# A change to a kernel

A Trainium2 kernel in raw Bass. Each change is traced through the code before it is run; then its result is given, and at the end why.

## The inputs

From the reference program:

~~~python
D_MODEL = 1024
BATCH = 1
SEQ = 512
DEPTH = 2
GRID_W = 64
CTX_LEN = 256
N_MIXERS = 2
N_CONV_LAYERS = (DEPTH + 1) // 2
N_ATTN_LAYERS = DEPTH // 2
CONV_WIDTH = 31
HEAD_DIM = 64
N_HEADS = D_MODEL // HEAD_DIM
N_KV_HEADS = N_HEADS // 4
GQA_GROUP = N_HEADS // N_KV_HEADS
QKV_DIM = (N_HEADS + 2 * N_KV_HEADS) * HEAD_DIM
WINDOW = 128
BLOCK = 128
ROPE_BASE = 10000.0
D_FF = 2816
FFN_CONV_WIDTH = 3
EPS = 1e-6
NEG = -1e30
DEPTH_2 = 1
MEM_LEN = 256
RMS_EPS = 1e-6
F_GROUPS = 8
F_GROUP_DIM = 64
F_WIDTH = F_GROUPS * F_GROUP_DIM
MLA_HEADS = 8
QK_NOPE_DIM = 64
QK_ROPE_DIM = 32
V_HEAD_DIM = 64
Q_LORA_RANK = 384
KV_LORA_RANK = 256
ROPE_THETA = 10000.0
Q_BLOCK = 128
MLA_OUT = MLA_HEADS * V_HEAD_DIM
MIX_WIDTH = F_WIDTH + MLA_OUT
IN_WIDTH = F_WIDTH + Q_LORA_RANK + KV_LORA_RANK + QK_ROPE_DIM
IN_SPLITS = (F_WIDTH, F_WIDTH + Q_LORA_RANK, F_WIDTH + Q_LORA_RANK + KV_LORA_RANK)
MEM_HEADS = 4
MEM_HEAD_DIM = D_MODEL // MEM_HEADS
N_EXPERTS = 16
CAPACITY_FACTOR = 2
def setup_inputs(seed=0):
    out = dict(first_inputs(seed))
    for name, value in second_inputs(seed + 1).items():
        if name != "x":
            out[name + "_2"] = value
    return out
def setup_inputs(seed=0):
    import zlib
    import numpy as np
    out = dict(_drawn_inputs(seed))
    spreads = {}
    factors = {'norm1_g': 3.033,
     'conv_b_pw1': 7.6,
     'conv_b_dw': 4.733,
     'conv_ln_g': 2.764,
     'conv_ln_b': 7.015,
     'conv_b_pw2': 5.133,
     'attn_sink': 64.0,
     'ffn_b_dw': 3.63,
     'g_mix_2': 4.56,
     'g_q_lat_2': 8.0,
     'g_kv_lat_2': 8.0,
     'g_mem_q_2': 8.0,
     'g_mem_kv_2': 8.0,
     'g_ffn_2': 4.058,
     'g_final_2': 8.017}
    for name, (base, spread) in spreads.items():
        noise = np.random.default_rng([zlib.crc32(name.encode()), seed]).standard_normal(out[name].shape)
        drawn = base * np.exp(spread * noise) if base else spread * noise
        out[name] = jnp.asarray(drawn.astype(out[name].dtype))
    for name, factor in factors.items():
        out[name] = (out[name] * factor).astype(out[name].dtype)
    return out
~~~

## The kernel

This version passes the check below. Parts that the changes do not touch are left out, as marked.

~~~python
import collections
import math
from contextlib import contextmanager
import numpy as np
import concourse.bass as bass
from concourse import mybir
F32 = mybir.dt.float32
F32R = mybir.dt.float32r
I32 = mybir.dt.int32
ACT = mybir.ActivationFunctionType
ALU = mybir.AluOpType
AX = mybir.AxisListType
P = 128
D = 1024
KD = D // P
HALF_K = KD // 2
LAT, CTX = 512, 256
# ... lines 18 to 30 left out
BLOCK = 128
# ... lines 32 to 69 left out
class Program:
    def __init__(self, nc, dram):
# ... lines 72 to 83 left out
        self.expert_landed = [nc_sem(f"expert_landed{i}") for i in range(N_SLOTS)]
# ... lines 85 to 90 left out
        at = self.small_end
# ... lines 92 to 96 left out
        self.SPARE = self.at("RAWPARTS", [P, RAWS, SLOT], F32R, at)
# ... lines 98 to 131 left out
    def region(self, start, end):
        return Region(self, start, end)
# ... lines 134 to 145 left out
    def prm(self, name, index=0, n=1):
# ... lines 147 to 153 left out
        self.prog, self.at_, self.end = prog, (start + 31) // 32 * 32, end
    def take(self, name, shape, dtype=F32):
        t = self.prog.at(f"{name}_{self.prog.stage_no}", shape, dtype, self.at_)
        self.at_ += (4 * math.prod(shape[1:]) + 31) // 32 * 32
        assert self.at_ <= self.end, (name, self.at_ - self.end)
        return t
# ... lines 160 to 185 left out
    slot = (g.base + s) % RAWS
# ... lines 187 to 194 left out
    at = g.base + s + SPLITS
# ... lines 196 to 207 left out
    at = g.base + s + SPLITS
# ... lines 209 to 227 left out
def multiply(prog, pe, g, i, s, xh, xl, segments, psum_free, before=0, ready=None):
# ... lines 229 to 242 left out
def multiply_all(prog, pe, g, xh, xl, segments, psum_free, ready, wait=lambda i, s: None, before=0):
# ... lines 244 to 265 left out
def multiply_first(prog, pe, g, xh, xl, segments, psum_free, ready, wait=lambda i, s: None, before=0):
# ... lines 267 to 282 left out
    prog.first_ring = prog.at("ADAW_0", [P, ADA_RING, 4 * 512], F32, prog.arena + 45536)
# ... lines 284 to 307 left out
LATER_RING = 3
# ... lines 309 to 313 left out
class Ada:
    def __init__(self, prog, first, end, ring, rows, products=None, turned_at=None, sem=None, landed=None, begun=0):
        self.prog, self.first, self.rounds, self.begun = prog, first, end - first, begun
# ... lines 317 to 326 left out
        slot = (n - self.begun) % self.n_slots
# ... lines 328 to 350 left out
        at = 32 * (self.first + i)
# ... lines 352 to 365 left out
        prog = self.prog
# ... lines 367 to 390 left out
    at = 0
# ... lines 392 to 397 left out
    at = 0
# ... lines 399 to 418 left out
    def __init__(self, prog, gain, shift, segments, reg=None):
        self.prog, self.gain, self.shift, self.segments = prog, gain, shift, segments
        self.tok = tok = segments[-1][1]
        self.out_hi, self.out_lo = prog.XNH, prog.XNL
        reg = reg or prog.region(prog.tmp, prog.top)
# ... lines 424 to 487 left out
        self.prog, self.sq, self.total = prog, squares, total
        prog.squares = total
# ... lines 490 to 504 left out
    reg = prog.region(prog.arena, prog.arena + 12 * tok)
# ... lines 506 to 535 left out
def conv_tap(prog, dve, steps, chunk, tap, others=0):
# ... lines 537 to 544 left out
def gated_convolution(prog, g, before):
    with prog.block("pw1") as block:
        before = before(prog.region(prog.arena, prog.arena + 26624))
        reg = prog.region(prog.arena, prog.top)
        V = prog.V = reg.take("V", [P, KD, VROOM])
        C = prog.C = reg.take("C", [P, DVE_CHUNKS, CLEN])
        prog.convolved = lambda k: C[:, k, :] if k < DVE_CHUNKS else V[:, k, 0:CLEN]
# ... lines 552 to 559 left out
        psum_free, sigmoid, gated, padded = prog.sem("psum_free"), prog.sem("sigmoid"), prog.sem("gated"), prog.sem("pad")
# ... lines 561 to 564 left out
        ring = prog.at("ADAW_2", [P, LATER_RING, 4 * 512], F32, prog.small_end + 2 * 24576)
# ... lines 566 to 574 left out
        def _(sp):
            def shift_chunk(c):
                sp.wait_ge(gated, 2 + DVE_CHUNKS + c + 1)
# ... lines 578 to 601 left out
        def _(act):
# ... lines 603 to 610 left out
            def step(i, s):
# ... lines 612 to 615 left out
                act.wait_ge(gated, 2 * i + s // 2 + 1)
# ... lines 617 to 625 left out
            def shift_chunk(c):
                act.wait_ge(gated, 2 + DVE_CHUNKS + c + 1)
# ... lines 628 to 645 left out
        def _(dve):
            dve.nop().then_inc(gated, 2)
# ... lines 648 to 657 left out
            def step(i, s):
# ... lines 659 to 666 left out
                ins.then_inc(gated, 1)
            taps = [Steps(dve, sem) for sem in tap_done]
            def work(spots):
                for c, tap in spots:
                    if tap == 0:
                        dve.wait_ge(gated, 2 + c + 1)
# ... lines 673 to 692 left out
        def _(pe):
            def wait(i, s):
                if s % 2 == 0:
                    pe.wait_ge(gated, 2 * i + s // 2 + 1)
# ... lines 697 to 707 left out
            def convolve(c):
                pe.wait_ge(diag, c + 1)
                if c == 1:
                    pe.wait_ge(gated, 2 + g.n // 2)
# ... lines 712 to 740 left out
            pe.wait_ge(gated, 2 + g.n // 2 - 1)
# ... lines 742 to 753 left out
        self.prog = prog
        reg = prog.region(prog.arena + 58464, prog.arena + 71392)
        self.tmp = reg.take("TMP", [P, 2, TOK])
        self.full = reg.take("FULL", [P, 2, TOK])
        reg = prog.region(prog.arena + 79584, prog.top)
# ... lines 759 to 945 left out
def conv_ffn(prog, ups, downs, layer, segments, gate, before, follow=None, totals=None):
# ... lines 947 to 949 left out
        reg = prog.region(prog.arena, prog.tmp)
# ... lines 951 to 958 left out
        after = follow and follow(psum_free, 2 * per)
# ... lines 960 to 1105 left out
def window_qkv(prog, g, before):
    with prog.block("qkv") as block:
        reg = prog.region(prog.arena, prog.top)
# ... lines 1109 to 1113 left out
        prog.MASKS = reg.take("MASKS", [P, 2, 5 * BLOCK])
# ... lines 1115 to 1117 left out
        behind = prog.region(late.at_, late.end)
        ring = late.take("ADAW", [P, LATER_RING, 4 * 512])
# ... lines 1120 to 1249 left out
def window_attention(prog, reg, psum_free, kept, loaded, roped, sined, ada):
    NB = LAT // BLOCK
    STEPS = HEADS // 2 * NB
    BUFS, AT = 3, 8
    T = reg.take("T", [P, BUFS, 2, AT + 5 * BLOCK])
    PT = reg.take("PT", [P, 2, 5, 2, BLOCK])
    stats = reg.take("STATS", [P, BUFS, 2, 4])
# ... lines 1257 to 1277 left out
    def sink(pool, n):
# ... lines 1279 to 1281 left out
        pool.tensor_copy(T[:, n % BUFS, :, AT - 1], nsink[:, 2 * t:2 * t + 2]).then_inc(sunk, 1)
# ... lines 1283 to 1361 left out
    def maxima(dve, n):
        dve.wait_ge(scored, n + 1)
        mask = prog.MASKS[:, 0 if n % NB == 0 else 1, 0:width(n)]
        for h in range(2):
            head = 2 * (n // NB) + h
            dve.tensor_tensor_reduce(T[:, n % BUFS, h, AT:AT + width(n)], PS[:, h, CTX:CTX + width(n)], mask,
                                     1.0, nsink[:, head:head + 1], ALU.add, ALU.min,
                                     stats[:, n % BUFS, h, 0:1]).then_inc(maxed, 1)
    def rest_on_vector(dve, behind_second):
        def normalise(n):
            for h in range(2):
                dve.wait_ge(exped, 2 * n + h + 1)
                dve.reciprocal(stats[:, n % BUFS, h, 2:3], stats[:, n % BUFS, h, 1:2]).then_inc(inverted, 1)
            for h in range(2):
                p = T[:, n % BUFS, h, AT:AT + width(n)]
                dve.wait_ge(inverted, 2 * n + h + 1)
                dve.tensor_scalar(p, p, stats[:, n % BUFS, h, 2:3], None, ALU.mult).then_inc(normed, 1)
# ... lines 1379 to 1393 left out
    def on_scalar(act, behind_second):
        def exponentials(n):
            act.wait_ge(sunk, n + 1)
            for h in range(2):
                p = T[:, n % BUFS, h, AT - 1:AT + width(n)]
                act.wait_ge(maxed, 2 * n + h + 1)
                act.activation(p, p, ACT.Exp, bias=stats[:, n % BUFS, h, 0:1], scale=-1.0,
                               accum_out=stats[:, n % BUFS, h, 1:2]).then_inc(exped, 1)
# ... lines 1402 to 1426 left out
EXPERTS, CAPACITY = 16, 64
# ... lines 1428 to 1430 left out
def mixing_input(prog, w_in, q_up, kv_up, psum_free, base):
    reg = prog.mix = prog.region(prog.arena, prog.top)
# ... lines 1433 to 1438 left out
    prog.mix_end = reg.at_
# ... lines 1440 to 1456 left out
    GROUP_DFT, RSTD = early.take("GROUPDFT", [P, 2, P]), early.take("RSTD", [P, LAT])
    sq = prog.region(prog.mix_end + 14 * LAT * 4, prog.top)
    SQX, SUMX = sq.take("SQX", [P, 2, 2, LAT]), sq.take("SUMX", [P, 2, LAT])
    WF = prog.region(prog.arena + 16384 + 8192 + 4096, prog.top).take("WF", [P, 4, P])
    xn = prog.region(prog.small_end + 24576, prog.small_end + 3 * 24576)
    PT, EO = xn.take("PTF", [P, 4, 2, 4 * P]), xn.take("EO", [P, 4, 2, 4 * P])
# ... lines 1463 to 1474 left out
    stats, first_root, second = prog.sem("stats"), prog.sem("first_root"), prog.sem("second")
# ... lines 1476 to 1500 left out
    X, XNH, XNL = prog.X, prog.XNH, prog.XNL
# ... lines 1502 to 1506 left out
    def chunk_on_scalar(act, k):
# ... lines 1508 to 1514 left out
        act.activation(SQX[:, k % 2, 1, :], X[:, k, 0:LAT], ACT.Square, scale=final[:, k, :]).then_inc(x_squared, 1)
# ... lines 1516 to 1518 left out
    def low_and_sums(dve, k):
# ... lines 1520 to 1522 left out
        if k >= 1:
# ... lines 1524 to 1526 left out
            dve.tensor_tensor(SUMX[:], SQX[:, 0, :, :] if k == 1 else SUMX[:], SQX[:, k % 2, :, :], ALU.add).then_inc(x_summed, 1)
# ... lines 1528 to 1540 left out
    def on_tensor(pe):
# ... lines 1542 to 1586 left out
        def sum_squares():
# ... lines 1588 to 1590 left out
            last.then_inc(stats, 1)
# ... lines 1592 to 1631 left out
    def on_scalar(act):
# ... lines 1633 to 1638 left out
        def keep_fourier(f):
            act.wait_ge(f_made, f + 1)
            t, half = f // 2, f % 2
# ... lines 1642 to 1647 left out
        for v, (g, u) in enumerate(units_of):
# ... lines 1649 to 1651 left out
            if v == 0:
                act.wait_ge(stats, 1)
# ... lines 1654 to 1656 left out
            if v == 2:
                act.wait_ge(wide, 1)
                act.activation(RSTD[:], upper(1), ACT.Copy).then_inc(rstd_kept, 1)
# ... lines 1660 to 1698 left out
    def on_vector(dve):
# ... lines 1700 to 1762 left out
        def keep_input(v):
            to, by = dest(v)
            dve.wait_ge(prog.unit_done, w_in.base + v + 1)
            dve.scalar_tensor_tensor(to, PS[:, v % 4, 0:LAT], by, RSTD[:], ALU.mult, ALU.mult).then_inc(psum_free, 1)
# ... lines 1767 to 1805 left out
def latent_attention(prog):
    with prog.block("mla") as block:
        reg = prog.region(prog.mix_end, prog.top)
# ... lines 1809 to 1813 left out
        T, PT = (T0, T1), (PT0, PT1)
# ... lines 1815 to 2002 left out
def memory_inputs(prog, gemms):
    with prog.block("mem_in") as block:
        reg = prog.region(prog.arena, prog.top)
        QM, KM = reg.take("QM", [P, KD, LAT]), reg.take("KM", [P, KD, CTX])
        VF, VT = reg.take("VF", [P, 2, CTX]), reg.take("VT", [P, KD, CTX // P, P])
        NB, RING, DIMS = LAT // BLOCK, 4, MEM_DIM // P
        STEPS = MEM_HEADS * NB
        T, PT, ZEROS = reg.take("T", [P, RING, CTX]), reg.take("PT", [P, 2, CTX]), reg.take("ZEROS", [P, CTX])
        stats = reg.take("STATS", [P, RING, 4])
# ... lines 2012 to 2020 left out
        units_of = [(n, g, u) for n, g in enumerate(order) for u in range(g.n)]
# ... lines 2022 to 2043 left out
        def _(pe):
# ... lines 2045 to 2061 left out
            def transposes(n):
# ... lines 2063 to 2067 left out
                for c in range(CTX // P):
                    last = pe.transpose(upper(2 + n % 2)[:, c * P:(c + 1) * P], T[:, n % RING, c * P:(c + 1) * P], prog.IDENT[:])
# ... lines 2070 to 2085 left out
            for v, (n, g, u) in enumerate(units_of):
# ... lines 2087 to 2115 left out
        def _(act):
            def square_memory(k):
                act.activation(SQM[:, k, :], memory(prog.X, k), ACT.Square).then_inc(squared_m, 1)
            def exponentials(n):
                act.wait_ge(least, n + 1)
                act.activation(T[:, n % RING, :], T[:, n % RING, :], ACT.Exp, bias=stats[:, n % RING, 0:1], scale=-1.0,
                               accum_out=stats[:, n % RING, 1:2]).then_inc(exped, 1)
            prog.use_table_of(act, ACT.Sqrt)
            for v, (n, g, u) in enumerate(units_of):
# ... lines 2125 to 2168 left out
        def _(dve):
            def gather(acc, sq, k, done, ready):
                dve.wait_ge(ready, k + 1)
                if k >= 2:
                    dve.wait_ge(done, k - 1)
                dve.tensor_tensor(acc[:], sq[:, 0, :] if k == 1 else acc[:], sq[:, k, :], ALU.add).then_inc(done, 1)
            dve.memset(ZEROS[:], 0.0).then_inc(zeroed, 1)
            def minima(n):
# ... lines 2177 to 2179 left out
                dve.tensor_tensor_reduce(T[:, n % RING, :], upper(n % 2)[:, 0:CTX], ZEROS[:], 1.0, 3e38, ALU.add, ALU.min,
                                         stats[:, n % RING, 0:1]).then_inc(least, 1)
            def normalise(n):
                dve.wait_ge(exped, n + 1)
                dve.reciprocal(stats[:, n % RING, 2:3], stats[:, n % RING, 1:2]).then_inc(sums_inverted, 1)
                dve.wait_ge(sums_inverted, n + 1)
                dve.tensor_scalar(T[:, n % RING, :], T[:, n % RING, :], stats[:, n % RING, 2:3], None, ALU.mult).then_inc(normed, 1)
# ... lines 2187 to 2194 left out
            for v, (n, g, u) in enumerate(units_of):
                if 2 <= v <= KD:
                    gather(ACC, SQ, v - 1, gathered, squared)
# ... lines 2198 to 2201 left out
                if v == 0:
                    for k in range(1, KD):
                        gather(ACCM, SQM, k, gathered_m, squared_m)
# ... lines 2205 to 2231 left out
                    minima(1)
                    normalise(0)
            for n in range(STEPS):
                if n + 1 < STEPS:
                    normalise(n + 1)
                if n + 2 < STEPS:
                    minima(n + 2)
# ... lines 2239 to 2248 stand in the diff
def gather_spots():
    spots = {(GROUP * (grp - 1) + 3 * k // KD, 3 * k % KD): (grp, k) for grp in range(2, GROUPS) for k in range(KD)}
    spots.update({(1 + k // 4, 2 * (k % 4)): (1, k) for k in range(KD)})
    return spots
def ring_slots(units):
    slots, before, use = [], [], []
    last, count = {}, collections.Counter()
    for g in range(units):
        if g < N_SLOTS:
            slot = FIRST_UNITS[g]
        else:
            slot = min((s for s in last if s not in ONE_USE), key=last.get)
# ... lines 2261 to 2266 left out
class Moe:
    def __init__(self, prog):
        at = prog.small_end + 24576
        self.XS = prog.at("XS", [P, KEPT_ROWS, KD, CAPACITY], F32, at)
        half = GROUP * KD * CAPACITY * 4
        self.spare = at + 2 * half + 2 * UNIT * 4
        ring = prog.small_end + 3 * 24576
        self.spare_end = ring - UNIT * 4
        self.HTH = prog.at("HTH", [P, LAT // P, D], F32R, ring)
        self.HTL = prog.at("HTL", [P, LAT // P, D], F32R, ring + 16384)
        self.S = prog.at("SLOTS", [P, LAT // P, KEPT_ROWS * CAPACITY], F32R, ring + 32768)
        self.slots_at = ring + 32768
        kept = prog.region(self.slots_at + 16384, prog.top)
        self.RANKS = kept.take("RANKS", [P, LAT], F32R)
        self.PICK = kept.take("PICKR", [P, EXPERTS], F32R)
        self.GATE_HI = kept.take("GATEHI", [P, LAT], F32R)
        self.GATE_LO = kept.take("GATELO", [P, LAT], F32R)
        self.SLOT_T = kept.take("SLOTT", [P, LAT // P, EXPERTS])
        self.IOTA = kept.take("IOTA", [P, CAPACITY])
        self.scratch = kept.at_
        self.scratch_end = (prog.top - (EARLY - 1) * UNIT * 4) // 64 * 64
# ... lines 2288 to 2294 stand in the diff
        self.half += [lambda c: prog.X[:, 2 * c:2 * c + 2, LAT:TOK]]
        self.half += [lambda c, t=t: t[:, c * 512:(c + 1) * 512] for t in others]
        self.slots, self.before, self.use = ring_slots(UNITS)
def memory_output(prog, g):
    moe = prog.moe
    with prog.block("router") as block:
# ... lines 2301 to 2309 stand in the diff
        squared, summed, meant = prog.sem("squared"), prog.sem("summed"), prog.sem("meant")
        root, inverted, step = prog.sem("root"), prog.sem("inverted"), prog.sem("step")
        logitsT, logits_kept, logits = prog.sem("logitsT"), prog.sem("logits_kept"), prog.sem("logits")
        exped, probs, rows, rows_kept = (prog.sem(n) for n in ("exped", "probs", "rows", "rows_kept"))
        turned, scaled, hT_hi, hT_lo = (prog.sem(n) for n in ("turned", "scaled", "hT_hi", "hT_lo"))
        slots, slot_turned, gate_hi = (prog.sem(n) for n in ("slots", "sturned", "gate_hi"))
        PS, E = prog.PS, slice(0, EXPERTS)
        upper = lambda slot: PS[:, slot, 512:1024]
        gain = prog.prm3("g_ffn", 2)
        blocks_of = [(t, h) for t in range(NT) for h in range(2)]
        spot = lambda n: PS[:, 2 + n // 2 % 2, n % 2 * 512:n % 2 * 512 + 512]
        @block.sync
        def _(sp):
            sp.dma_start(moe.R[:], prog.dram["router"]).then_inc(landed, 16)
            sp.dma_start(moe.IOTA[:], prog.dram["iota"]).then_inc(landed, 16)
            for u in range(g.n):
                load_ahead(prog, sp, g, u // 4, u % 4)
            for u, slot in enumerate(FIRST_UNITS):
                if slot < EARLY:
# ... lines 2329 to 2339 stand in the diff
            def score(k):
                pe.wait_ge(psum_free, 4 + k + 1)
                if k == 0:
                    pe.wait_ge(gained, 1)
                last = pe.matmul(upper(0), RG[:, k, :], X[:, k, 0:LAT], start=(k == 0), stop=(k == KD - 1))
                if k == KD - 1:
                    last.then_inc(logitsT, 1)
            def turn(n):
                if n >= 4:
                    pe.wait_ge(scaled, n - 3)
                t, h = blocks_of[n]
                for k in range(4):
                    last = pe.transpose(spot(n)[:, k * P:(k + 1) * P], X[:, 4 * h + k, t * P:(t + 1) * P], prog.IDENT[:])
                last.then_inc(turned, 1)
# ... lines 2354 to 2360 left out
            for t in range(NT):
                last = pe.matmul(upper(1)[:, t:t + 1], SUMX[:, t * P:(t + 1) * P], prog.ONES[:, 0:1], start=True, stop=True)
            last.then_inc(meant, 1)
            pe.wait_ge(logits_kept, 1)
            for t in range(NT):
                last = pe.transpose(PS[:, 0, t * EXPERTS:(t + 1) * EXPERTS], LT[E, t * P:(t + 1) * P], prog.IDENT[E, E])
            last.then_inc(logits, 1)
            turn(0)
            turn(1)
            pe.wait_ge(probs, 1)
            for t in range(NT):
                last = pe.transpose(PS[E, 1, t * P:(t + 1) * P], L[:, t, :], prog.IDENT[:])
            last.then_inc(rows, 1)
            for n in range(2, len(blocks_of)):
                turn(n)
            idle_products(prog, pe, 1, 45)
            pe.wait_ge(slots, 1)
            for t in range(NT):
                last = pe.transpose(PS[:, 0, t * EXPERTS:(t + 1) * EXPERTS], WORK[E, t * P:(t + 1) * P], prog.IDENT[E, E])
# ... lines 2380 to 2382 left out
        def _(act):
            def keep_turned(n):
# ... lines 2385 to 2388 left out
                act.activation(T[:, n % 2, :], spot(n), ACT.Copy, scale=RSTD[:, t:t + 1]).then_inc(scaled, 1)
                act.wait_ge(scaled, n + 1)
                act.activation(HTH[:, t, h * 512:(h + 1) * 512], T[:, n % 2, :], ACT.Copy).then_inc(hT_hi, 1)
            prog.use_table_of(act, ACT.Sqrt)
            for u in range(g.n):
# ... lines 2394 to 2397 left out
                act.activation(SQX[:, u % 2, :], X[:, u, 0:LAT], ACT.Square).then_inc(squared, 1)
            act.wait_ge(logitsT, 1)
            act.activation(LT[E, :], PS[E, 0, 512:1024], ACT.Copy).then_inc(logits_kept, 1)
            act.wait_ge(meant, 1)
            act.activation(RSTD[:], upper(1)[:, 0:NT], ACT.Sqrt, bias=prog.EPSC[:, 0:1]).then_inc(root, 1)
            prog.use_table_of(act, ACT.Exp)
            act.wait_ge(step, 3)
            act.activation(L[:], L[:], ACT.Exp).then_inc(exped, 1)
# ... lines 2406 to 2408 left out
            act.activation(WORK[E, :], PS[E, 1, 0:LAT], ACT.Copy).then_inc(rows_kept, 1)
            for n in range(1, len(blocks_of)):
                keep_turned(n)
            act.activation(moe.PICK[E, :], prog.IDENT[E, E], ACT.Copy)
            act.activation(moe.GATE_HI[E, :], PS[E, 1, 0:LAT], ACT.Copy).then_inc(gate_hi, 1)
            act.wait_ge(slot_turned, 1)
            act.activation(moe.SLOT_T[:].rearrange("p a b -> p (a b)"), PS[:, 0, 0:NT * EXPERTS], ACT.Copy)
        @block.gpsimd
        def _(pool):
            for n, (t, h) in enumerate(blocks_of):
                pool.wait_ge(hT_hi, n + 1)
                to = slice(h * 512, (h + 1) * 512)
                pool.tensor_tensor(HTL[:, t, to], T[:, n % 2, :], f32(HTH[:, t, to]), ALU.subtract).then_inc(hT_lo, 1)
        @block.vector
        def _(dve):
# ... lines 2424 to 2427 left out
            def add_square(k):
# ... lines 2429 to 2431 left out
                dve.tensor_tensor(SUMX[:], SQX[:, 0, :] if k == 1 else SUMX[:], SQX[:, k % 2, :], ALU.add).then_inc(summed, 1)
            dve.wait_ge(landed, 32)
            dve.tensor_tensor(RG[:, :, E], RG[:, :, E], gain[:, :, 0:1].to_broadcast([P, KD, EXPERTS]), ALU.mult).then_inc(gained, 1)
# ... lines 2435 to 2442 left out
            dve.reciprocal(RSTD[:], RSTD[:]).then_inc(inverted, 1)
            dve.wait_ge(inverted, 1)
            dve.wait_ge(logits, 1)
            pl = PS[:, 0, 0:NT * EXPERTS].rearrange("p (t e) -> p t e", e=EXPERTS)
            wide = lambda s: s.unsqueeze(2).to_broadcast([P, NT, EXPERTS])
            then(dve.tensor_tensor(L[:], pl, wide(RSTD[:]), ALU.mult))
            then(dve.reduce_max(stats[:, 0, :], L[:], AX.X))
            then(dve.tensor_tensor(L[:], L[:], wide(stats[:, 0, :]), ALU.subtract))
            dve.wait_ge(exped, 1)
            then(dve.reduce_sum(stats[:, 0, :], L[:], AX.X))
            then(dve.reciprocal(stats[:, 1, :], stats[:, 0, :]))
            dve.tensor_tensor(L[:], L[:], wide(stats[:, 1, :]), ALU.mult).then_inc(probs, 1)
            dve.wait_ge(rows_kept, 1)
            for _ in range(CAPACITY // 8):
                then(dve.max(TOP[E, :], WORK[E, :]))
                then(dve.match_replace(WORK[E, :], TOP[E, :], WORK[E, :], -1.0))
            then(dve.tensor_scalar(SEL[E, :], WORK[E, :], 0.0, None, ALU.is_lt))
            then(dve.tensor_tensor_scan(RANK[E, :], SEL[E, :], SEL[E, :], 0.0, ALU.add, ALU.max))
            dve.tensor_tensor(WORK[E, :], RANK[E, :], SEL[E, :], ALU.mult).then_inc(slots, 1)
            dve.tensor_tensor(moe.RANKS[E, :], RANK[E, :], SEL[E, :], ALU.mult)
            dve.wait_ge(gate_hi, 1)
            dve.tensor_tensor(moe.GATE_LO[E, :], PS[E, 1, 0:LAT], f32(moe.GATE_HI[E, :]), ALU.subtract)
PART = 4
# ... lines 2466 to 2471 stand in the diff
    return 0 if e == 0 else 2 * PART + ROUND * (e - 1)
def first_down(e):
    return 3 * PART + ROUND * e if e < LAST_E else 2 * PART + ROUND * e
def load_unit(prog, sp, g):
    moe = prog.moe
    slot, src = moe.slots[g], prog.dram["experts"][g]
    if len(moe.whole[slot].shape) == 3:
        src = src.rearrange("p (a b) -> p a b", b=TOK - LAT)
    sp.dma_start(moe.whole[slot], src).then_inc(prog.expert_landed[slot], 16)
def experts(prog, last_gain, out):
    moe = prog.moe
    with prog.block("moe") as block:
        reg = prog.region(moe.scratch, moe.scratch_end)
        YH, YL = reg.take("YH", [P, 512], F32R), reg.take("YL", [P, 512], F32R)
        ST = reg.take("ST", [P, 2, LAT], F32R)
        A, B = reg.take("A", [P, 512]), reg.take("B", [P, 512])
        spare = prog.region(moe.spare, moe.spare_end)
        HT = spare.take("HT", [P, HALF_K, 2, CAPACITY])
        SIL = spare.take("SIL", [P, HALF_K, 2, CAPACITY])
        prod, gate = spare.take("PROD", [P, LAT]), spare.take("GATE", [P, 2])
        XS, X, NT = moe.XS, prog.X, LAT // P
        gain = prog.prm3("g_ffn", 2)
        one_hot, gathered = prog.sem("one_hot"), prog.sem("gathered")
        rows_kept = [prog.sem("rows_kept_by_act"), prog.sem("rows_kept_by_dve")]
        bank = lambda n: prog.PS[:, n // 2, n % 2 * 512:n % 2 * 512 + 512]
        banks = lambda n: prog.PS[:, :, :].rearrange("p s (h t) -> p (s h) t", h=2)[:, n:n + 2, :]
        A_PS, B_PS, AT_PS, BT_PS, Y_PS = (bank(n) for n in (0, 7, 1, 2, 3))
        PAIRS_PS = (banks(4), banks(6), banks(4), banks(6))
        spots = gather_spots()
        G_PS = [bank(4)[:, 0:GROUP * CAPACITY], bank(5)[:, 0:GROUP * CAPACITY]]
        def rows_of(grp, k):
            return XS[:, grp % 2 * GROUP:(grp % 2 + 1) * GROUP, k, :], G_PS[k % 2].rearrange("p (e s) -> p e s", s=CAPACITY)
        done, hot, gated, ranked = prog.sem("done"), prog.sem("hot"), prog.sem("gated"), prog.sem("ranked")
        a_kept, b_kept, a_turned, b_turned = (prog.sem(n) for n in ("a_kept", "b_kept", "a_turned", "b_turned"))
        silu, hidden, y_hi, y_lo = (prog.sem(n) for n in ("silu", "hidden", "y_hi", "y_lo"))
        scattered, added = prog.sem("scattered"), prog.sem("added")
        ends = prog.region(prog.small_end + 24576, prog.small_end + 24576 + 16384)
# ... lines 2509 to 2511 left out
        mean, rstd = A_PS[:, 0:LAT // 4], BT_PS
        LAST_Y_PS = (A_PS, Y_PS, A_PS, Y_PS)
# ... lines 2514 to 2519 left out
        def _(sp):
            for g in range(N_SLOTS, UNITS):
                sp.wait_ge(done, moe.before[g] + 1)
                load_unit(prog, sp, g)
# ... lines 2524 to 2528 left out
        def _(pe):
            def unit(g, j, x, ps):
                slot = moe.slots[g]
                pe.wait_ge(prog.expert_landed[slot], 16 * moe.use[g])
                for n in range(2):
                    k = 2 * j + n
                    for half in range(2):
                        last = pe.matmul(ps[64 * half:64 * half + 64, :], x(k), moe.half[slot](2 * n + half),
                                         start=(k == 0), stop=(k == KD - 1))
                last.then_inc(done, 1)
            def last_down(pair):
                slot = moe.slots[first_down(LAST_E) + pair]
                pe.wait_ge(prog.expert_landed[slot], 16 * moe.use[first_down(LAST_E) + pair])
                for k in range(KD):
                    for half in range(2):
                        at = 2 * k + half
                        last = pe.matmul(LAST_Y_PS[pair][64 * half:64 * half + 64, pair * P:(pair + 1) * P],
                                         HT[:, k % HALF_K, k // HALF_K, :],
                                         moe.half[slot](at // 4)[:, at % 4 * P:(at % 4 + 1) * P], start=(k == 0), stop=(k == KD - 1))
                last.then_inc(done, 1)
            def last_scatter(pair, e, y_hl, start, stop):
                for n, y in enumerate(y_hl):
                    for half in range(2):
                        rows = slice(64 * half, 64 * half + 64)
                        last = pe.matmul(LAST_PAIRS_PS[pair][:, half, :], y[rows, pair * P:(pair + 1) * P], ST[rows, e % 2, :],
                                         start=(start and n == 0), stop=(stop and n == 1))
                return last
            def rank_rows(e):
                pick = moe.PICK[0:EXPERTS, e:e + 1].to_broadcast([EXPERTS, P])
                pe.matmul(AT_PS, pick, moe.RANKS[0:EXPERTS, :], start=True, stop=True)
# ... lines 2559 to 2569 stand in the diff
                                         start=(t == 0 and n == 0), stop=(t == NT - 1 and n == 1))
                last.then_inc(gathered, 1)
            def turn(x, ps, ready):
                for c in range(HALF_K):
                    last = pe.transpose(ps[:, c * P:(c + 1) * P], x[:, c * P:(c + 1) * P], prog.IDENT[:])
                last.then_inc(ready, 1)
            def scatter(e, pair):
# ... lines 2577 to 2581 left out
                for n, y in enumerate((YH, YL)):
                    for half in range(2):
                        rows = slice(64 * half, 64 * half + 64)
                        last = pe.matmul(PAIRS_PS[pair][:, half, :], y[rows, pair * P:(pair + 1) * P], ST[rows, e % 2, :],
# ... lines 2586 to 2591 left out
                last.then_inc(summed, 1)
            gathers = [(0, k) for k in range(KD)]
            def gather_here(e, j):
                if (e, j) in spots:
                    gathers.append(spots[e, j])
                    gather(*gathers[-1])
            def rows_ready():
# ... lines 2599 to 2618 stand in the diff
                    unit(first_gate(e + 1) + j, j, lambda k: XS[:, (e + 1) % KEPT_ROWS, k, :], A_PS)
                    if j == 1:
                        pe.wait_ge(b_kept, e + 1)
                        turn(B, BT_PS, b_turned)
                    gather_here(e, PART + j)
                rows_ready()
                if e >= 1:
# ... lines 2626 to 2631 left out
                for j in range(PART):
                    unit(first_down(e) + j, j, lambda k: HT[:, k % HALF_K, k // HALF_K, :], Y_PS)
# ... lines 2634 to 2636 left out
            for j in range(PART):
                unit(first_up(LAST_E) + j, j, lambda k: XS[:, LAST_E % KEPT_ROWS, k, :], B_PS)
                if j == 1:
                    pe.wait_ge(a_kept, LAST_E + 1)
                    pe.wait_ge(gated, LAST_E)
                    turn(A, AT_PS, a_turned)
# ... lines 2643 to 2647 left out
            pe.wait_ge(gated, LAST_E + 1)
            turn(B, BT_PS, b_turned)
# ... lines 2650 to 2667 left out
        def _(act):
            def keep_rows(grp, k):
                if k % 2 == 0:
                    act.wait_ge(gathered, KD * grp + k + 1)
                    to, ps = rows_of(grp, k)
                    act.activation(to, ps, ACT.Copy, scale=gain[:, k, 0:1]).then_inc(rows_kept[0], 1)
            def keep_here(e, js):
                for j in js:
                    if (e, j) in spots:
# ... lines 2677 to 2683 stand in the diff
                act.wait_ge(a_turned, e + 1)
                act.activation(SIL[:].rearrange("p c h s -> p (c h s)"), AT_PS, ACT.Silu).then_inc(silu, 1)
                keep_here(e, range(1, PART))
                act.wait_ge(done, first_up(e) + PART)
                act.activation(B[:], B_PS, ACT.Copy).then_inc(b_kept, 1)
                keep_here(e, range(PART, KD))
                if e < LAST_E:
                    act.wait_ge(done, first_gate(e + 1) + PART)
                    act.activation(A[:], A_PS, ACT.Copy).then_inc(a_kept, 1)
                    act.wait_ge(done, first_down(e) + PART)
                    if e >= 1:
                        act.wait_ge(scattered, 4 * e)
                    act.wait_ge(gated, e + 1)
# ... lines 2697 to 2704 left out
            for pair in range(4):
                cols = slice(pair * P, (pair + 1) * P)
                act.wait_ge(done, first_down(LAST_E) + pair + 1)
# ... lines 2708 to 2715 left out
        def _(dve):
# ... lines 2717 to 2720 left out
            def mark(grp):
                for t in range(NT):
                    cols = slice(grp % 2 * GROUP * CAPACITY, (grp % 2 + 1) * GROUP * CAPACITY)
                    dve.tensor_tensor(moe.S[:, t, cols].rearrange("p (e s) -> p e s", s=CAPACITY),
                                      moe.IOTA[:].unsqueeze(1).to_broadcast([P, GROUP, CAPACITY]),
                                      moe.SLOT_T[:, t, grp * GROUP:(grp + 1) * GROUP].unsqueeze(2).to_broadcast([P, GROUP, CAPACITY]),
                                      ALU.is_equal).then_inc(one_hot, 1)
            def keep_rows(grp, k):
                if k % 2 == 1:
                    dve.wait_ge(gathered, KD * grp + k + 1)
                    to, ps = rows_of(grp, k)
                    dve.tensor_scalar(to, ps, gain[:, k, 0:1], None, ALU.mult).then_inc(rows_kept[1], 1)
            def keep_here(e, js):
                for j in js:
                    if (e, j) in spots:
                        keep_rows(*spots[e, j])
# ... lines 2737 to 2745 left out
            def slots_and_gate(e):
                dve.wait_ge(ranked, e + 1)
                dve.tensor_scalar(ST[:, e % 2, :], AT_PS, prog.prm("slot"), None, ALU.is_equal).then_inc(hot, 1)
                dve.wait_ge(hot, e + 1)
                dve.tensor_tensor_reduce(prod[:], f32(ST[:, e % 2, :]), BT_PS, 1.0, 0.0, ALU.mult, ALU.add,
                                         gate[:, e % 2:e % 2 + 1]).then_inc(gated, 1)
            for e in range(LAST_E):
                keep_here(e, range(PART + 1))
                hide(e)
                keep_here(e, range(PART + 1, KD))
# ... lines 2756 to 2788 left out
def build(nc, dram, out):
    prog = Program(nc, dram)
    gemms = {n: Gemm(n, dram[n], k) for n, k in GEMMS}
    order = list(gemms.values())
# ... lines 2793 to 2799 left out
    prog.moe = Moe(prog)
# ... lines 2801 to 2817 left out
    add("moe", lambda: experts(prog, prog.prm("final_2", 0, 8), out))
# ... lines 2819 to 2826 left out
def columns(v):
    return v.reshape(-1, P).T
def both(a, b):
    return np.stack([a, b], axis=-1).reshape(P, -1)
# ... lines 2831 to 2833 left out
def features(x):
    return x.T.reshape(-1, P, x.shape[0]).transpose(1, 0, 2)
def axial_tables():
# ... lines 2837 to 2840 left out
    ang = np.concatenate([row[:, None] * inv, col[:, None] * inv], axis=-1).T
    return np.stack([np.tile(np.cos(ang), (4, 1)), np.tile(np.sin(ang), (4, 1))], axis=1).astype(np.float32)
def rotation(size, at, half):
    r = np.zeros((size, size), np.float32)
    for m in range(at, size):
        if (m - at) % (2 * half) < half:
            r[m + half, m] = -1.0
        else:
            r[m - half, m] = 1.0
    return r
def window_order():
    group = HEADS // KV_HEADS
    return [group * (2 * p + half) + j for p in range(2) for j in range(group) for half in range(2)]
def layouts(x, c, ctx, c_ctx, ada_w, ada_b, norm1_g, norm2_g, final_g, conv_w_pw1, conv_b_pw1, conv_w_dw, conv_b_dw,
# ... lines 2855 to 2859 left out
    a["xT"] = np.concatenate([features(x[0]), features(ctx[0])], axis=2)
# ... lines 2861 to 2865 left out
        for grp in range(2):
# ... lines 2867 to 2871 left out
    a["qkv"] = np.concatenate([units(kv[:, 1]), units(kv[:, 0]), units(q)])
# ... lines 2873 to 2880 left out
    near = [np.concatenate(m, axis=1) for m in ((free, right, free), (left, free, right))]
    a["masks"] = np.stack([np.concatenate([np.zeros((P, CTX)), m], axis=1) for m in near], axis=1).astype(np.float32)
# ... lines 2883 to 2893 left out
    w = np.concatenate([conv_w_dw[0], np.zeros((1, D), np.float32)]).reshape(SHIFTS, SHIFT, KD, 4, 32)
# ... lines 2895 to 2897 left out
    a["w_in"] = units(np.concatenate([w_latent, np.tile(w_kr, (1, P // ROPE)), w_f], axis=1))
    wq, wkv = w_q_up_2[0].reshape(Q_RANK, MLA_HEADS, QK), w_kv_up_2[0].reshape(KV_RANK, MLA_HEADS, NOPE + V_DIM)
    in_rows = [4 * g + i for g in range(MLA_HEADS // 4) for i in (0, 2, 1, 3)]
    a["q_up"] = units(np.concatenate([wq[:, in_rows, NOPE:].reshape(Q_RANK, -1), wq[:, :, :NOPE].reshape(Q_RANK, -1)], axis=1))
    a["kv_up"] = units(np.concatenate([wkv[:, :, :NOPE].reshape(KV_RANK, -1), wkv[:, :, NOPE:].reshape(KV_RANK, -1)], axis=1))
# ... lines 2903 to 2905 left out
    turn = np.outer(n[:P], n) % LAT * (2 * np.pi / LAT)
    dft = np.stack([np.cos(turn), -np.sin(turn)], axis=1) / np.sqrt(LAT)
    a["dft"] = dft.reshape(P, 2, P, 4).transpose(0, 3, 1, 2).astype(np.float32)
    turn = np.outer(n[:64], n[:64]) % 64 * (2 * np.pi / 64)
    a["group_dft"] = np.stack([np.kron(np.eye(2), np.cos(turn)), np.kron(np.eye(2), np.sin(turn))], axis=1).astype(np.float32) / 8
    a["w_fourier"] = np.zeros((P, 4, P), np.float32)
    for grp in range(8):
# ... lines 2913 to 2917 left out
    a["router"][:, :, :EXPERTS] = w_router_2[0].reshape(KD, P, EXPERTS).transpose(1, 0, 2)
    a["iota"] = np.tile(np.arange(1, CAPACITY + 1, dtype=np.float32), (P, 1))
    w = np.stack([w_exp_gate_2[0], w_exp_up_2[0], w_exp_down_2[0]], axis=1)
    last = w[-1, 2].reshape(KD, P, 2, 4, P).transpose(3, 1, 0, 2, 4).reshape(PART, P, UNIT)
    w = w.reshape(EXPERTS, 3, PART, 2, P, D).transpose(0, 1, 2, 4, 3, 5).reshape(EXPERTS, 3, PART, P, UNIT)
    w[-1, 2] = last
    order = [(0, 0)]
# ... lines 2925 to 2930 stand in the diff
    freq = np.float32(1) / np.float32(10000.0) ** (np.arange(0, ROPE, 2, dtype=np.float32) / np.float32(ROPE))
    prm["freq"] = np.tile(freq, P // len(freq))[:, None]
    prm["slot"] = (np.arange(P) % CAPACITY + 1.0)[:, None]
    prm["pick"] = np.zeros((P, 8), np.float32)
    for j in range(4):
        for t in range(2):
            prm["pick"][32 * j + t, 2 * j + t] = 1.0
# ... lines 2938 to 2940 left out
        at, n = PARAMS[name]
# ... lines 2942 to 2954 left out
~~~

## The check

Each version is built for the chip and then run in the instruction-level simulator with its race detector on. The run must end, and the outputs must be finite and agree with the reference within bounds. A version can fail by a data race, a semaphore race, a deadlock, NaN or inf, wrong values, a read of memory that it has not written, or a refusal by the build. The simulator fills memory that was never written with NaN and refuses most reads of bytes that still belong to an earlier tile.

## Change 1, to the kernel above

~~~diff
--- before.py
+++ after.py
@@ -2239,10 +2239,11 @@
                 if n % NB == 0 and n > 0:
                     keep_lo(n // NB - 1)
             keep_lo(MEM_HEADS - 1)
-EARLY, N_SLOTS = 8, 14
-STRIPS, SPARE, MARKS_END, ROWS_A, ROWS_B, OUTPUTS, NEXT_ROWS = range(EARLY - 1, N_SLOTS)
-ONE_USE = (STRIPS, OUTPUTS, NEXT_ROWS)
-FIRST_UNITS = list(range(EARLY - 1)) + [SPARE, MARKS_END, ROWS_A, ROWS_B, OUTPUTS, NEXT_ROWS, STRIPS]
+EARLY, N_SLOTS = 8, 16
+STRIPS, SPARE, MARKS_END, ROWS_A, ROWS_B, OUTPUTS, NEXT_ROWS, HIDDEN, COPIES = range(EARLY - 1, N_SLOTS)
+AFTER_SUMS = (OUTPUTS, COPIES)
+ONE_USE = (STRIPS, OUTPUTS, NEXT_ROWS, HIDDEN, COPIES)
+FIRST_UNITS = [0, 1, 2, HIDDEN, 3, COPIES] + list(range(4, EARLY - 1)) + [SPARE, MARKS_END, OUTPUTS, ROWS_A, ROWS_B, NEXT_ROWS, STRIPS]
 UNIT = 2 * D
 GROUP, GROUPS = 4, EXPERTS // 4
 KEPT_ROWS = 2 * GROUP
@@ -2288,7 +2289,9 @@
         self.R = kept.take("R", [P, KD, P])
         self.unsplit = kept.at_
         early = [prog.at(f"RAWM{j}", [P, UNIT], F32, self.scratch_end + j * UNIT * 4) for j in range(EARLY - 1)]
-        spots = (ring - UNIT * 4, self.slots_at + 8192, at + 2 * half, at + 2 * half + UNIT * 4, self.scratch, at + half)
+        spots = (ring - UNIT * 4, self.slots_at + 8192, at + 2 * half, at + 2 * half + UNIT * 4, self.scratch, at + half,
+                 self.spare, self.scratch + UNIT * 4)
+        self.unused_rows, self.behind_copies = at, self.scratch + 2 * UNIT * 4
         others = [prog.at(f"RAWM{SPARE + j}", [P, UNIT], F32, a) for j, a in enumerate(spots)]
         self.whole = [t[:] for t in early] + [prog.X[:, :, LAT:TOK]] + [t[:] for t in others]
         self.half = [lambda c, t=t: t[:, c * 512:(c + 1) * 512] for t in early]
@@ -2301,9 +2304,10 @@
         reg = prog.region(moe.unsplit, moe.scratch_end)
         NT = LAT // P
         X, HTH, HTL, RG = prog.X, moe.HTH, moe.HTL, moe.R
-        SQX, SUMX, T = reg.take("SQX", [P, 2, LAT]), reg.take("SUMX", [P, LAT]), reg.take("TURNED", [P, 2, 512])
-        L, stats, TOP = reg.take("L", [P, NT, EXPERTS]), reg.take("STATS", [P, 2, NT]), reg.take("TOP", [P, 8])
-        RSTD = reg.take("RSTD", [P, NT])
+        SQX, SUMX = reg.take("SQX", [P, 2, LAT]), reg.take("SUMX", [P, LAT])
+        behind, rows_room = prog.region(moe.behind_copies, moe.scratch_end), prog.region(moe.unused_rows, moe.unused_rows + 8192)
+        L, stats, TOP = behind.take("L", [P, NT, EXPERTS]), behind.take("STATS", [P, 2, NT]), behind.take("TOP", [P, 8])
+        RSTD, T = behind.take("RSTD", [P, NT]), rows_room.take("TURNED", [P, 2, 512])
         later = prog.region(moe.slots_at, moe.slots_at + 8192)
         WORK, SEL, RANK, LT = (later.take(n, [P, LAT]) for n in ("WORK", "SEL", "RANK", "LT"))
         psum_free, landed, gained = prog.sem("psum_free"), prog.sem("landed"), prog.sem("gained")
@@ -2329,11 +2333,14 @@
                     load_unit(prog, sp, u)
             sp.wait_ge(prog.unit_done, g.base + g.n)
             for u, slot in enumerate(FIRST_UNITS):
-                if slot >= EARLY and slot != OUTPUTS:
+                if slot >= EARLY and slot not in AFTER_SUMS:
                     load_unit(prog, sp, u)
             sp.wait_ge(logitsT, 1)
             sp.wait_ge(summed, KD - 1)
-            load_unit(prog, sp, FIRST_UNITS.index(OUTPUTS))
+            sp.wait_ge(meant, 1)
+            for u, slot in enumerate(FIRST_UNITS):
+                if slot in AFTER_SUMS:
+                    load_unit(prog, sp, u)
             sp.wait_ge(landed, 32)
         @block.tensor
         def _(pe):
@@ -2466,6 +2473,7 @@
 ROUND = 3 * PART
 UNITS = PART * 3 * EXPERTS
 LAST_E = EXPERTS - 1
+GATE_0, UP_0 = (0, 2, 4, 5), (1, 3, 6, 7)
 def first_up(e):
     return PART + ROUND * e
 def first_gate(e):
@@ -2559,11 +2567,13 @@
                 pe.matmul(BT_PS, pick, moe.GATE_HI[0:EXPERTS, :], start=True, stop=False)
                 pe.matmul(BT_PS, pick, moe.GATE_LO[0:EXPERTS, :], start=False, stop=True).then_inc(ranked, 1)
             def gather(grp, k):
-                if k < 2:
+                if k < 2 and grp > 0:
                     pe.wait_ge(one_hot, NT * (grp + 1))
                 if KD * grp + k >= 2:
                     pe.wait_ge(rows_kept[k % 2], (KD * grp + k) // 2)
                 for t in range(NT):
+                    if k == 0 and grp == 0:
+                        pe.wait_ge(one_hot, t + 1)
                     for n, src in enumerate((moe.HTH, moe.HTL)):
                         last = pe.matmul(G_PS[k % 2], src[:, t, k * P:(k + 1) * P],
                                          moe.S[:, t, grp % 2 * GROUP * CAPACITY:(grp % 2 + 1) * GROUP * CAPACITY],
@@ -2599,20 +2609,41 @@
                 for by in range(2):
                     pe.wait_ge(rows_kept[by], sum(k % 2 == by for _, k in gathers))
             idle_products(prog, pe, 1, 4)
-            for k in range(KD):
+            def first_rows(j):
+                pe.wait_ge(rows_kept[0], j + 1)
+                pe.wait_ge(rows_kept[1], j + 1)
+            def gate_0(j):
+                unit(GATE_0[j], j, lambda k: XS[:, 0, k, :], A_PS)
+            def up_0(j):
+                unit(UP_0[j], j, lambda k: XS[:, 0, k, :], B_PS)
+            for k in range(3):
                 gather(0, k)
-            rows_ready()
-            for j in range(PART):
-                unit(first_gate(0) + j, j, lambda k: XS[:, 0, k, :], A_PS)
+            first_rows(0)
+            gate_0(0)
+            up_0(0)
+            gather(0, 3)
+            gather(0, 4)
+            first_rows(1)
+            gate_0(1)
+            up_0(1)
+            for k in range(5, KD):
+                gather(0, k)
+            first_rows(2)
+            gate_0(2)
+            first_rows(3)
+            gate_0(3)
+            up_0(2)
+            pe.wait_ge(a_kept, 1)
+            turn(A, AT_PS, a_turned)
+            up_0(3)
             for e in range(LAST_E):
                 if e >= 2:
                     pe.wait_ge(added, 4 * (e - 1))
-                for j in range(PART):
+                for j in range(PART if e >= 1 else 0):
                     unit(first_up(e) + j, j, lambda k: XS[:, e % KEPT_ROWS, k, :], B_PS)
                     if j == 1:
                         pe.wait_ge(a_kept, e + 1)
-                        if e >= 1:
-                            pe.wait_ge(gated, e)
+                        pe.wait_ge(gated, e)
                         turn(A, AT_PS, a_turned)
                     gather_here(e, j)
                 for j in range(PART):
@@ -2677,7 +2708,7 @@
                         keep_rows(*spots[e, j])
             for k in range(0, KD, 2):
                 keep_rows(0, k)
-            act.wait_ge(done, PART)
+            act.wait_ge(done, GATE_0[-1] + 1)
             act.activation(A[:], A_PS, ACT.Copy).then_inc(a_kept, 1)
             for e in range(EXPERTS):
                 keep_here(e, range(0, 1))
@@ -2925,6 +2956,7 @@
     for e in range(EXPERTS):
         order += [(e, 1), (e + 1, 0), (e, 2)] if e + 1 < EXPERTS else [(e, 1), (e, 2)]
     a["experts"] = np.concatenate([w[e, part] for e, part in order])
+    a["experts"][list(GATE_0 + UP_0)] = np.concatenate([w[0, 0], w[0, 1]])
     for name, v, w in (("g_mix", g_mix_2, g_mix_2), ("g_mem", g_mem_q_2, g_mem_kv_2), ("g_ffn", g_ffn_2, g_ffn_2)):
         prm[name] = both(columns(v[0]), columns(w[0]))
     prm["g_q"], prm["g_kv"], prm["final_2"] = columns(g_q_lat_2[0]), columns(g_kv_lat_2[0]), columns(g_final_2)
~~~

### Trace

1. The diff, hunk by hunk.
 - Constants: N_SLOTS goes from 14 to 16; HIDDEN=14, COPIES=15, a new FIRST_UNITS order and AFTER_SUMS.
 - Moe: two more addresses in `spots`, plus `unused_rows` and `behind_copies`.
 - Router buffers: L, STATS, TOP and RSTD move to `behind`; TURNED moves to `unused_rows`.
 - Router `sp`: OUTPUTS and COPIES load after an added `meant` wait.
 - GATE_0 and UP_0 are unit numbers.
 - gather: the first group's `one_hot` wait becomes one per t.
 - PE of experts: expert 0's gathers, gate and up products interleave over banks 4/5, 0 and 7; the e=0 up loop is dropped.
 - act: the first `done` wait becomes 6.
 - layouts: the first eight units are permuted.

2. Slot list. EARLY-1=7, so STRIPS=7, SPARE=8, MARKS_END=9, ROWS_A=10, ROWS_B=11, OUTPUTS=12, NEXT_ROWS=13, HIDDEN=14, COPIES=15: nine names over `range(7, 16)`. FIRST_UNITS reads [0,1,2,14,3,15,4,5,6,8,9,12,10,11,13,7], which is 16 entries with no slot repeated. `others` yields eight tiles, indices 8 to 15 of `whole` and `half`, in the order of the names. `expert_landed` is sized by N_SLOTS, so it grows with the list.

3. Addresses. half = 4*8*64*4 = 8192 and UNIT*4 = 8192. With `at`=small_end+24576: XS takes at..at+16384, ROWS_A at+16384, ROWS_B at+24576, and `self.spare` = at+32768. `ring` = at+49152, so spare_end = at+40960. HIDDEN fills at+32768..at+40960 exactly and ends where SPARE begins. S is 4*512*4 = 8192 bytes, leaving MARKS_END behind it. COPIES is scratch+8192..scratch+16384 and `behind` starts at its end. No two slots overlap.

4. Space. `behind` needs 256+32+32+32 = 352 bytes, so it ends at scratch+16736. Before, 4096 (R) + 4096 + 2048 + 4096 + 352 = 14688. Growth is 2048 bytes. kept holds 2048+64+2048+2048+256+256 = 6720, so scratch = small_end+106496+16384+6720 = small_end+129600. The region's assert therefore needs small_end+203680 <= top. The lines setting small_end and top are left out, so the total cannot be formed; a 2 KiB growth remains a residual risk.

5. Can the COPIES load hit live router data? R is at scratch..+4096, SQX at +4096..+8192 and SUMX at +8192..+10240. COPIES covers SUMX. Its last reader is the PE loop ending `last.then_inc(meant, 1)`, after four matmuls on SUMX. TensorE completes matmuls in program order (the Trainium skill, "TensorE: Matmul & The Clock Gate"), so meant=1 covers all four. `sp.wait_ge(meant, 1)` stands before the loads. For OUTPUTS, `logitsT` covers the RG reads and `summed` >= 7 covers the SQX reads. TURNED, L and RSTD are no longer there.

6. Does TURNED at `at` collide? It is 4096 bytes in XS rows 0..3. NEXT_ROWS begins at at+8192. The old occupant of that range is the normalised-input area. keep_turned(n)'s leading waits are left out, but it reads `spot(n)`, which the PE fills by transposes after its products. pool's `hT_hi` wait still orders its reads. XS is next written in the following block.

7. HIDDEN in the router loads only after `sp.wait_ge(prog.unit_done, g.base + g.n)`, like ROWS_B in the same area. OUTPUTS and COPIES are filtered by `slot not in AFTER_SUMS`. No wait of SP feeds `meant` backwards, since all needed router loads are issued earlier.

8. Layout against use. The order list puts gate 0 at units 0..3 and up 0 at 4..7. The assignment sends w[0,0][0..3] to 0, 2, 4, 5 and w[0,1][0..3] to 1, 3, 6, 7. `unit(GATE_0[j], j, ...)` and `unit(UP_0[j], j, ...)` consume exactly those. Numpy evaluates from `w`, not from the array being overwritten. Units from 8 on stay in place, and first_gate(1)=8 matches.

9. PE order of units: gate_0(0)=0, up_0(0)=1, gate_0(1)=2, up_0(1)=3, gate_0(2)=4, gate_0(3)=5, up_0(2)=6, up_0(3)=7. The order is numeric, so `done` = unit+1 still holds. `sp.wait_ge(done, moe.before[g] + 1)` for g=16 waits for a past unit. The reusable slots number 16-5 = 11, as before (14-3). That count closes.

10. Gathers, traced. gather(0,0) waits one_hot 1, 2, 3, 4 as t runs; `mark` increments once per t in that order. gather(0,1) has no wait, but the PE has already passed 4. gather(0,2) waits rows_kept[0]>=1. first_rows(0) needs k=0 and k=1 kept, both gathered: no cycle. gather 3 waits rows_kept[1]>=1; gather 4 waits rows_kept[0]>=2. first_rows(1) needs k=2,3 kept, which is what unit j=1 reads. Gathers 5, 6, 7 wait 2, 3, 3. first_rows(2) and first_rows(3) cover k=4..7. Each wait names an increment whose gather precedes it on PE.

11. Do interleaved accumulation groups clear each other? The gathers use banks 4 and 5, A_PS bank 0, B_PS bank 7. The Trainium skill, "PSUM — Partial Sum Buffer", confines a first matmul's clear to its bank and written quadrants. The two halves in `unit` write partitions 0..63 and 64..127, different quadrants. No open group is disturbed. Bank 7 belongs to PAIRS_PS too, but scattering starts later. act reads bank 4 while PE works in 0 or 7: another bank. PE returns to bank 4 only past the rows_kept wait.

12. Is COPIES overwritten before its use? In experts, YH, YL and ST take scratch..+8192, A +8192..+10240, B +10240..+12288. COPIES is unit 5, gate_0(3). A is written after `act.wait_ge(done, GATE_0[-1] + 1)`, 5+1 = 6, met only when unit 5 completes. The six also complete A_PS: gate units are the 1st, 3rd, 5th and 6th. B waits done >= 4+4 = 8. Both close.

13. Is HIDDEN overwritten early? It carries unit 3. HT, SIL, PROD and GATE sit there, 6144+32 bytes. SIL is written after `act.wait_ge(a_turned, e + 1)`, and turn(A) follows unit 6 on PE. PROD and GATE need `ranked`; the call of rank_rows(0) is left out, but rank_rows writes AT_PS and BT_PS, which the e=0 transposes also use, inside the later rounds. hide's body is left out; its product needs SIL.

14. Other one-use slots. OUTPUTS is still unit 11. NEXT_ROWS moves from unit 12 to 14, down(0) j=2; group 1 rows are first gathered at spot (1, 0), after e=0's down products on PE. STRIPS moves to unit 15, also down(0).

15. Deadlock at a_kept. PE runs gate_0(3) and up_0(2), then waits a_kept 1. act first keeps k=0,2,4,6, all gathered by then, waits done 6 and copies A. No circle. In the loop, e=0 runs no up units; `gather_here(0, j)` loses nothing, since every spots key has e >= 1. For e=1, `pe.wait_ge(gated, e)` equals the old guarded wait. A_PS's overwrite by unit 8 follows the a_kept wait.

16. Weighing. The riskiest new access is the COPIES tile lying over SUMX and then A: `sp.wait_ge(meant, 1)` and `act.wait_ge(done, GATE_0[-1] + 1)` close it. HIDDEN under SIL is closed by the a_turned wait. What stays open is the 2048-byte growth against an unseen top, and left-out end code. No fault appears in the printed lines; the forecast is a pass.

Verdict before the run: it passes the check (chance of passing: 85 in 100).

### Result

The version passed the check.

## Why change 1 passed

A near version failed with a data race:

~~~text
RaceCondition: Single-core race (core 0)
WRITE(ST_10_17364) without proper synchronization with prior op READ(RAWM12_105) which is PE instruction #10214, but this WRITE is only synchronized with PE instructions through #10207.
Prior Instruction I-17910 :  PE Matmult out=[dt.float32@PS_set+1536:[[4096, 64], [1, 512]]] in=[dt.float32@RAWM12_105_set+1024:[[2048, 128], [1, 512]], dt.float32@HT_10_17367_set+384:[[512, 128], [1, 64]]] start_tensor_calc=False stop_tensor_calc=False tile_size=(128, 64) tile_position=(0, 0) 
[cut]
~~~

From that version to this one:

~~~diff
--- before.py
+++ after.py
@@ -2244,5 +2244,5 @@
 AFTER_SUMS = (OUTPUTS, COPIES)
 ONE_USE = (STRIPS, OUTPUTS, NEXT_ROWS, HIDDEN, COPIES)
-FIRST_UNITS = [0, 1, 2, HIDDEN, 3, COPIES] + list(range(4, EARLY - 1)) + [SPARE, MARKS_END, ROWS_A, ROWS_B, OUTPUTS, NEXT_ROWS, STRIPS]
+FIRST_UNITS = [0, 1, 2, HIDDEN, 3, COPIES] + list(range(4, EARLY - 1)) + [SPARE, MARKS_END, OUTPUTS, ROWS_A, ROWS_B, NEXT_ROWS, STRIPS]
 UNIT = 2 * D
 GROUP, GROUPS = 4, EXPERTS // 4
~~~

The weak point is OUTPUTS. The tile sits at `self.scratch` (`RAWM12`), where `YH`, `YL` and `ST` are later taken: 8192 bytes, with `ST` at +4096. `slots_and_gate(0)` writes `ST[:, 0, :]` after `dve.wait_ge(ranked, e + 1)`, so every PE read of those bytes of OUTPUTS must come before the matmul that raises `ranked`.

The change puts HIDDEN and COPIES early in `FIRST_UNITS`, which would push OUTPUTS from unit 11 to unit 13. This version places it ahead of ROWS_A and ROWS_B, so it stays unit 11, the last gate unit of expert 1. The kernel before the change also had it at 11.

The near version left it at 13, the second unit of `first_down(0)` = 12. Its message fits: the read goes to `PS_set+1536` (`Y_PS`, bank 3), with `RAWM12` at +1024 and `HT` at +384, so j=1, k=3, first half. Elements 1024 to 1535 are exactly `ST[:, 0, :]`. The write was ordered only through #10207; the read is #10214.

The `rank_rows(0)` call is left out. The message likely puts it just before unit 12, four matmuls to a unit. Unit 11 is then earlier on PE, and the Trainium skill's TensorE page says matmuls complete in program order. The rule is from the code and message.

On a chip. No chip run of this version is shown, and a pass in the simulator leaves that open.

The trace in hindsight. The forecast was right. The nearest to the deciding fact was step 14, "OUTPUTS is still unit 11", a correct recount but left without its reason. Step 12 put `YH`, `YL` and `ST` at scratch..+8192, yet the trace never set `ST` against the OUTPUTS tile there, and step 16 ranked COPIES as riskiest. Steps 6, 13 and 4 rested partly on left-out lines: the waits of `keep_turned`, the body of `hide` and the call of `rank_rows(0)`, and the values of small_end and top. The pass settles step 4's space doubt for the build and the ordering doubts for the simulator's detector.

To carry over. When tiles are inserted early in a load order whose slots lie under later scratch buffers, recount the unit number of every displaced slot, and check that its last matmul still precedes the semaphore that releases the overlapping write.
